# A change to a kernel

A Trainium2 kernel in raw Bass. Each change is traced through the code before it is run; then its result is given, and at the end why.

## The inputs

From the reference program:

~~~python
D_MODEL = 1024
BATCH = 1
SEQ = 256
DEPTH = 2
GRID_W = 64
CTX_LEN = 256
EPS = 1e-6
ROPE_THETA = 10000.0
Q_BLOCK = 128
FOURIER_WIDTH = D_MODEL // 4
FOURIER_GROUPS = 4
FOURIER_GROUP_DIM = FOURIER_WIDTH // FOURIER_GROUPS
DIFF_WIDTH = D_MODEL - FOURIER_WIDTH
DIFF_HEAD_DIM = 64
DIFF_V_DIM = 2 * DIFF_HEAD_DIM
DIFF_HEADS = DIFF_WIDTH // DIFF_V_DIM
IN_WIDTH_EVEN = 3 * DIFF_WIDTH + FOURIER_WIDTH
ATTN_SCALE = DIFF_HEAD_DIM ** -0.5
LAMBDA_STD = 0.1
CONV_WIDTH = 31
D_FF = -(-8 * D_MODEL // (3 * 256)) * 256
HEAD_DIM = 64
CONV_CH = 256
CONV_WIDTH_2 = 3
HGRN_HEADS = 4
HGRN_DK = 64
HGRN_DV = 64
HGRN_QK = HGRN_HEADS * HGRN_DK
HGRN_WIDTH = HGRN_HEADS * HGRN_DV
CHUNK = 64
FOX_HEADS = 8
FOX_WIDTH = FOX_HEADS * HEAD_DIM
MIX_WIDTH = CONV_CH + HGRN_WIDTH + FOX_WIDTH
MIX_IN_SIZES = (CONV_CH, CONV_CH, CONV_CH,
                HGRN_QK, HGRN_QK, HGRN_WIDTH, HGRN_WIDTH,
                FOX_WIDTH, FOX_WIDTH, FOX_WIDTH, FOX_HEADS)
D_FF_2 = 2816
def setup_inputs(seed=0):
    out = dict(first_inputs(seed))
    for name, value in second_inputs(seed + 1).items():
        if name != "x":
            out[name + "_2"] = value
    return out
def setup_inputs(seed=0):
    import zlib
    import numpy as np
    out = dict(_drawn_inputs(seed))
    spreads = {}
    factors = {'ev_lambda_q2': 8.0,
     'od_pw1_b': 6.774,
     'od_dw_b': 3.988,
     'od_ln_b': 5.133,
     'od_pw2_b': 3.319,
     'ffn1_norm_2': 3.728,
     'hgrn_out_gain_2': 7.802,
     'fox_q_gain_2': 8.0,
     'fox_k_gain_2': 8.0,
     'ffn2_norm_2': 5.632}
    for name, (base, spread) in spreads.items():
        noise = np.random.default_rng([zlib.crc32(name.encode()), seed]).standard_normal(out[name].shape)
        drawn = base * np.exp(spread * noise) if base else spread * noise
        out[name] = __import__('jax').numpy.asarray(drawn.astype(out[name].dtype))
    for name, factor in factors.items():
        out[name] = (out[name] * factor).astype(out[name].dtype)
    return out
~~~

## The kernel

This version passes the check below. Parts that the changes do not touch are left out, as marked.

~~~python
from contextlib import ExitStack
import numpy as np
import concourse.bass as bass
from concourse import mybir
F32 = mybir.dt.float32
F32R = mybir.dt.float32r
U8 = mybir.dt.uint8
ALU = mybir.AluOpType
ACT = mybir.ActivationFunctionType
AX = mybir.AxisListType
P = 128
D = 1024
KD = D // P
# ... lines 14 to 16 left out
KF = FF // P
NC = KF // 2
HALF = 256
CH = 2 * HALF
SLAB = 2048
RING = 4
RAW = 5
SCRATCH = 8192
EPS = 1e-6
GRID_W, ROPE_THETA, HD = 64, 10000.0, 64
# ... lines 27 to 36 left out
SHARED = {
# ... lines 38 to 46 left out
    "hg_levels": "hg_q hg_q1 hg_q2",
    "hg_heads": "hg_sum hg_var hg_rstd hg_og hg_normed hg_gated",
# ... lines 49 to 55 stand in the diff
    "exponents": "lam_exp lb_exp",
    "diff_squares": "diff_sq diff_std",
# ... lines 58 to 73 left out
    def up(self, name, key=0, step=1):
        assert (name, key) not in self.table, (name, key)
        shared = SEMAPHORE.get(name, name)
        self.n[shared] = self.n.get(shared, 0) + step
        self.table[name, key] = self.n[shared]
        return self.sem(name), step
    def at(self, name, key=0):
        return self.sem(name), 1 if self.known is None else self.known[name, key]
def row_tiles(w):
# ... lines 83 to 92 stand in the diff
        def parts(slot):
            v = slot[:, :].rearrange("p (k n) -> p k n", k=4)
            return [(v[:, :, 0:HALF], va[:, ks, ca:ca + HALF]), (v[:, :, HALF:CH], vb[:, ks, cb:cb + HALF])]
        add(parts)
    def down_slab(w, s):
        def parts(slot):
# ... lines 99 to 110 stand in the diff
            d = slot[:, :].rearrange("p (k n) -> p k n", k=KD)
            return [(d[:, 4 * h:4 * h + 4, :], v[:, 4 * h:4 * h + 4, c0:c0 + HALF]) for h in range(2)]
        add(parts)
    def ada(l, mod, s):
        first["ada", l, mod, s] = len(slabs)
        v, c0, k0 = row_tiles(A["ada_w"][l, :, :]), mod * D + s // 2 * CH, 4 * (s % 2)
        def parts(slot):
# ... lines 118 to 131 stand in the diff
    first["w_in"] = len(dense)
    for half in range(2):
        for mod in range(2):
            for s in range(2):
                ada(0, mod, 2 * half + s)
        in_slab(0, half)
    for c in (1, 2):
        for half in range(2):
# ... lines 140 to 142 left out
    for c in (2, 3, 4):
        ada(0, c, 0)
        for half in range(2):
            ada(0, c, 1 + half)
            if c < 4:
                in_slab(c + 1, half)
            else:
                down_slab(w_out, DOWN0[half])
# ... lines 151 to 161 stand in the diff
        for kind in ("ffn1", "mix", "ffn2"):
            if kind == "mix":
                w = A["w_mix_in_2"][l, :, :]
                first[f"up{p}"] = len(dense)
# ... lines 166 to 170 left out
                down(f"down{p}", A["w_mix_out_2"][l, :, :])
            else:
                w = A[f"{kind}_w_in_2"][l, :, :]
# ... lines 174 to 192 stand in the diff
def background(jobs):
# ... lines 194 to 196 left out
    it = run()
    def step(n=1):
        for _ in range(n):
            next(it, None)
    return step
def program(nc, A, out, known):
    ctx = ExitStack()
    with ctx:
        counts = Counts(nc, ctx, known)
        up, at = counts.up, counts.at
        used_bytes = [-(-nc.sbuf_base // 32) * 32]
        def tile_at(name, shape, offset, dt=F32):
            return nc.alloc_sbuf_tensor_at(name, list(shape), dt, offset=offset)
# ... lines 210 to 214 left out
        raw = [place(f"raw{r}", [P, SLAB]) for r in range(RAW)]
# ... lines 216 to 228 left out
        GATE = place("GATE", [P, 2, D])
        used_bytes[0] = gate_at + 14592
        IDENT = place("IDENT", [P, P])
        COLS = place("COLS", [P, A["cols"].shape[1]])
        CS = place("CS", [P, KD, 32])
        MODS = place("MODS", [P, 2, 4, KD])
        MODC = place("MODC", [P, 2, KD])
        cst_at = used_bytes[0]
# ... lines 237 to 249 left out
        bank = [ctx.enter_context(nc.psum_tensor(f"bank{b}", [P, 512], F32)) for b in range(8)]
        acc = [[bank[4 + 2 * t + n] for n in range(2)] for t in range(T)]
        tok = [slice(t * P, (t + 1) * P) for t in range(T)]
        ROW = tile_at("ROW", [P, D], gate_at + 8192)
        UROW = tile_at("UROW", [P, T, 2560], ht_at)
# ... lines 255 to 274 left out
        B1 = tile_at("B1", [P, 2 * D], ht_at)
        UR = tile_at("UR", [P, T, D], ht_at + 8192)
        WH = tile_at("WH", [P, 2, D], ht_at + 16384)
        ZR = tile_at("ZR", [P, 4, T, HALF], ht_at + 24576)
        ZI = [tile_at(f"ZI{j}", [P, T, HALF], ht_at + 32768 + 2048 * j) for j in range(2)]
# ... lines 280 to 285 stand in the diff
        TAPW = tile_at("TAPW", [P, HALF], gate_at + 13312)
# ... lines 287 to 322 left out
        vec = A["vec"]
        def col(name, n=KD):
            return COLS[:, vec[name]:vec[name] + n]
        slabs, first, dense = weight_slabs(A)
        quarter_at = {g: key[1:] for key, g in first.items() if key[0] == "ada"}
# ... lines 328 to 339 left out
        def tensor_engine(pe):
# ... lines 341 to 348 left out
            def half_chunk(d, half, groups, signal=True, between=None):
                r = ready(d)
                for k in range(4):
                    if between is not None and k == 2:
                        between()
                    kk = 4 * half + k
# ... lines 355 to 360 left out
            def ada_slab(l, mod, s, b):
                g = first["ada", l, mod, s]
                r = g % RAW
                pe.wait_ge(*at(f"landed{r}", (g, 1)))
                w = raw[r][:, :].rearrange("p (k n) -> p k n", k=4)
                for k in range(4):
                    o = 32 * k
                    last = pe.matmul(b[o:o + 32, :], CS[:, 4 * (s % 2) + k, :], w[:, k, :], start=(s % 2 == 0),
                                     stop=(s % 2 == 1), tile_position=(0, o))
                last.then_inc(*up("ada_used", (l, mod, s)))
            def ada_turn(l, mod, b, halves=(0, 1)):
                pe.wait_ge(*at("row", (l, mod, halves[-1])))
                for h in halves:
                    for k in range(4 * h, 4 * h + 4):
                        last = pe.matmul(b[:, 2 * k:2 * k + 2], ROW[0:98, k * P:(k + 1) * P], SUM[0:98, P:P + 2], start=True,
                                         stop=True)
                if halves[-1] == 1:
                    last.then_inc(*up("ada_turned", (l, mod)))
            def ada_gate(l, mod, h, b):
                pe.wait_ge(*at("row", (l, mod, 1)))
# ... lines 381 to 386 stand in the diff
                    for k in (2 * i, 2 * i + 1):
# ... lines 388 to 391 left out
            def turn_half(mod, h):
                pe.wait_ge(*at("row", (0, mod, h)))
                for k in range(4):
                    kk = 4 * h + k
# ... lines 396 to 677 left out
            def first_chunks(p, between, after):
                d = first[f"up{p}"]
                def products(c, half, t):
                    r = (d + 2 * c + half) % RING
                    for k in range(4):
                        kk = 4 * half + k
                        last = three(bank[2 * c + t][:, :], XTh[:, kk, tok[t]], XTl[:, kk, tok[t]],
                                     hi[r][:, k * CH:(k + 1) * CH], lo[r][:, k * CH:(k + 1) * CH], kk == 0, kk == KD - 1)
                    return last
                pe.wait_ge(*at("xt_hi", (p, 0, 1)))
                pe.wait_ge(*at("xt_lo", (p, 0, 1)))
                for c in range(2):
                    for half in range(2):
                        ready(d + 2 * c + half)
                        products(c, half, 0)
                        if (c, half) == (1, 0):
                            turn(p, 1)
                            after()
                pe.wait_ge(*at("xt_hi", (p, 1, 1)))
                pe.wait_ge(*at("xt_lo", (p, 1, 1)))
                for c in range(2):
                    products(c, 0, 1).then_inc(*up("used", d + 2 * c))
                    if c:
                        between()
                    products(c, 1, 1).then_inc(*up("used", d + 2 * c + 1))
            def x_groups(c):
                return [(bank[2 * (c % 2) + t], XTh, XTl, t) for t in range(T)]
            def ffn(p):
                f, d = FFNS[p], first[f"up{p}"]
                def turn_chunk(c, b):
                    pe.wait_ge(*at("hidden", (f, c, 1)))
                    if c:
                        pe.wait_ge(*at("ht_lo", (f, c - 1)))
                    for k in range(2):
                        for t in range(T):
# ... lines 713 to 742 stand in the diff
                    if c >= 2:
# ... lines 744 to 768 stand in the diff
                pe.wait_ge(*at("o_lo", DOWN0[s]))
# ... lines 770 to 772 left out
            down(0, XTh, XTl, last_pair, DOWN0, before_w_out)
# ... lines 774 to 783 left out
            def inverse(c):
# ... lines 785 to 789 left out
                          start=True, stop=False)
# ... lines 791 to 803 stand in the diff
                    for q in range(4):
                        rows = slice(32 * q, 32 * q + TAPS)
# ... lines 806 to 808 left out
            first_chunks(1, taps, lambda: None)
# ... lines 810 to 826 stand in the diff
            for i in range(4):
# ... lines 828 to 833 left out
            def before_pw2(s):
                pe.wait_ge(*at("ln_hi", s))
# ... lines 836 to 845 stand in the diff
                pe.wait_ge(*at("fox_logf", l))
# ... lines 847 to 860 left out
            def hgrn_products(l, i, lhs, rhs, b):
                for h in range(HG_H):
                    for t in range(T):
                        part = slice((h % 2) * HD, (h % 2 + 1) * HD)
# ... lines 865 to 868 left out
            def hgrn_cross(l, b):
                for h in range(HG_H):
                    part = slice((h % 2) * HD, (h % 2 + 1) * HD)
# ... lines 872 to 1065 left out
        def scalar_engine(act):
# ... lines 1067 to 1074 left out
            def ada_row(l, mod, h, b):
                if h == 0 and (l, mod) != (0, 0):
                    before = ADA[ADA.index((l, mod)) - 1]
                    if before == (0, 1):
                        act.wait_ge(*at("ada_turned", (0, 1, 1)))
                    elif before[1] in (2, 5):
                        act.wait_ge(*at("gate_sum", (*before, 1)))
                    else:
                        act.wait_ge(*at("ada_turned", before))
                act.wait_ge(*at("ada_used", (l, mod, 2 * h + 1)))
# ... lines 1085 to 1090 stand in the diff
            def high(name, i, dst, src, made):
                act.wait_ge(*made)
                act.activation(dst, src, ACT.Copy).then_inc(*up(name, i))
            act.dma_start(COLS[:, :], A["cols"]).then_inc(*up("cols_in", 0, 16))
            act.dma_start(SUM[:, :], A["sum"]).then_inc(*up("small_in", 0, 16))
# ... lines 1096 to 1101 left out
            def squares(n, src, loaded):
                act.wait_ge(*at(loaded))
                for t in range(T):
# ... lines 1105 to 1107 left out
                    act.activation(ST[:, o:o + 1], ST[:, o:o + 1], ACT.Sqrt, scale=1.0 / D,
                                   bias=col("eps", 1)).then_inc(*up("std_in", (n, t)))
# ... lines 1110 to 1275 left out
            def down(p, late, after=None):
                nslab, d = DOWNS[p][0], first[f"down{p}"]
                if p < 9:
                    table(ACT.Sqrt, (p, "sqrt"))
                for s in range(nslab - 3):
                    if late is not None and s == 0:
                        late()
                    split(d + s + RING)
                    if after:
                        after(s)
                rows(p, 0)
                if p < 9:
                    turn(p, 0)
                split(d + nslab - 3 + RING)
                split(d + nslab - 2 + RING)
                if two_first(p):
                    split(d + nslab - 1 + RING)
                rows(p, 1)
            def first_chunk(p):
# ... lines 1295 to 1298 left out
                if p not in SHIFTED:
# ... lines 1300 to 1303 left out
                    act.activation(ST[:, 0:T], ST[:, 0:T], ACT.Sqrt, scale=1.0 / D, bias=col("eps", 1)).then_inc(*up("std2", p))
                if p in FFNS:
                    table(ACT.Silu, (p, "silu"))
                split(d + RING)
            def ffn(p):
                f, d = FFNS[p], first[f"up{p}"]
                def turn_chunk(c, b):
# ... lines 1311 to 1338 stand in the diff
                    for t in range(T):
                        act.activation(SG[:, t, :], bank[2 * (c % 2) + t][:, 0:HALF], ACT.Silu,
                                       scale=1.0 if p in SHIFTED else ST[:, t:t + 1]).then_inc(*up("gated_ffn", (f, c, t)))
                    split(d + 2 * c + 1 + RING)
                if p == 2:
# ... lines 1344 to 1367 stand in the diff
                    first_chunk(1)
# ... lines 1369 to 1373 left out
                else:
                    split(d + 2 * c + RING)
                    if c >= 2:
                        for t in range(T):
                            conv_row(c - 2, t)
# ... lines 1379 to 1391 stand in the diff
            for t in range(T):
# ... lines 1393 to 1398 left out
                act.activation(LN[:, t, 7:8], LN[:, t, 6:7], ACT.Sqrt, scale=1.0 / D,
                               bias=col("eps", 1)).then_inc(*up("ln_std", t))
            table(ACT.Silu, "ln_silu")
            for i in range(4):
                act.wait_ge(*at("ln_turned", i))
                for k in (2 * i, 2 * i + 1):
                    last = act.activation(FULL[:, k, :], bank[i][:, (k % 2) * S:(k % 2 + 1) * S], ACT.Silu,
# ... lines 1406 to 1415 stand in the diff
                act.wait_ge(*at("hg_dec", (l, lv)))
                act.activation(E2[:, :, :], E2[:, :, :], ACT.Exp).then_inc(*up("hg_exp", (l, lv)))
            def fox_key(l, i, b):
                act.wait_ge(*at("fox_turned", (l, 2 + i)))
                act.activation(QKT[:, 4 + 2 * i:6 + 2 * i, :], bank[b][:, :].rearrange("p (k s) -> p k s", k=2),
                               ACT.Identity, scale=col(f"foxk{l}", 1)).then_inc(*up("fox_k", (l, i)))
# ... lines 1422 to 1427 left out
            def fox_softmax(l, i):
                b0 = 2 if i % 2 else 4
                act.wait_ge(*at("fox_low", (l, i)))
                for x in range(2):
                    if i >= 2:
                        act.wait_ge(*at("fox_pturned", (l, i - 2, x)))
                    for t in (1, 0):
                        n, o = (t + 1) * P, 0 if t else 2 * P
                        last = act.activation(FP[i % 2][x][:, o:o + n], bank[b0 + x][:, o:o + n], ACT.Exp,
                                              bias=fox_stat(i, 3 * x + (0 if t else 2), 1), accum_out=fox_stat(i, 6 + 2 * x + t, 1))
# ... lines 1438 to 1559 left out
        def vector_engine(dve):
# ... lines 1561 to 1569 left out
            def ada_mods(l, mod, b):
                n = (0, 1, None, 2, 3)[mod]
                sums = b[:, 0:2 * KD].rearrange("p (k c) -> p k c", c=2)
                o = vec[f"ada_b{l}"] + mod * KD
                bias = COLS[:, o:o + KD]
                dve.wait_ge(*at("ada_turned", (l, mod)))
                dve.tensor_tensor(MODS[:, l, n, :], sums[:, :, 0], bias, ALU.add).then_inc(*up("mods", (l, n, 0)))
                if n % 2:
                    gain = col(f"mix{l}" if n == 1 else f"ffn{l}")
# ... lines 1579 to 1584 stand in the diff
                o = vec["ada_b0"] + mod * KD
                bias = COLS[:, o + 4 * h:o + 4 * h + 4]
                dve.wait_ge(*at("ada_turned", (0, mod, h)))
                dve.tensor_tensor(MODC[:, mod, ks], sums[:, ks, 1], bias, ALU.add).then_inc(*up("modc", (mod, name)))
                dve.tensor_tensor(MODS[:, 0, mod, ks], sums[:, ks, 0], bias, ALU.add).then_inc(*up("mods", (0, mod, name, 0)))
                if mod == 1:
                    dve.wait_ge(*at("mods", (0, mod, name, 0)))
                    dve.scalar_tensor_tensor(out=MODS[:, 0, mod, ks], in0=MODS[:, 0, mod, ks], scalar=1.0, in1=col("mix0")[:, ks],
                                             op0=ALU.add, op1=ALU.mult).then_inc(*up("mods", (0, mod, name, 1)))
# ... lines 1594 to 1600 left out
            def columns_of(name, banks, pairs, gains, shifts, h, l, k0=0, key=lambda i: i, between=None):
                for i in pairs:
# ... lines 1603 to 1613 left out
                    ks = slice(k0 + 2 * i, k0 + 2 * i + 2)
# ... lines 1615 to 1786 left out
            split(d + 13)
# ... lines 1788 to 1793 stand in the diff
                    dve.wait_ge(*at("used", first[f"down{p}"] + DOWNS[p][0] - 1))
                for n in range(2):
                    cols = slice(n * 512, n * 512 + 512)
                    src = sums_of(p)[t][n][:, :]
                    if gate is None:
                        half = 0.5 if DOWNS[p][0] == NC else 1.0
# ... lines 1800 to 1846 left out
            def down(p, late, after=None):
                nslab, d = DOWNS[p][0], first[f"down{p}"]
                for s in range(nslab - 3):
                    if late is not None and s == 0:
                        late()
                    split(d + s + RING)
                    if after:
                        after(s)
                rows(p, 0)
                if p < 9:
                    turn(p, 0)
                if p - 1 in MIXES:
                    rows(p, 1)
                    split(d + nslab - 3 + RING)
                else:
                    split(d + nslab - 3 + RING)
                    split(d + nslab - 2 + RING)
                    rows(p, 1)
            def first_chunk(p):
# ... lines 1866 to 1874 left out
                split(d + RING)
            def ffn(p, during=None):
                f, d = FFNS[p], first[f"up{p}"]
                def turn_chunk(c, b):
# ... lines 1879 to 1887 stand in the diff
                        if p not in SHIFTED:
                            dve.wait_ge(*at("rstd2", p))
# ... lines 1890 to 1896 stand in the diff
                        dve.wait_ge(*at("gated_ffn", (f, c, t)))
                        if p in SHIFTED:
                            last = dve.tensor_tensor(HID[:, t, :], SG[:, t, :], b[:, HALF:CH], ALU.mult)
                        else:
                            last = dve.scalar_tensor_tensor(out=HID[:, t, :], in0=b[:, HALF:CH], scalar=ST[:, t:t + 1],
# ... lines 1902 to 1915 stand in the diff
            def multiply(c):
# ... lines 1917 to 1934 left out
            for c in range(4):
# ... lines 1936 to 1945 left out
                for t in range(T):
                    b = bank[2 * (c % 2) + t]
                    dve.tensor_tensor(SG[:, t, :], b[:, HALF:CH], B1[:, gs], ALU.add).then_inc(*up("biased", (c, t, 0)))
                    dve.tensor_tensor(HID[:, t, :], b[:, 0:HALF], B1[:, cs], ALU.add).then_inc(*up("biased", (c, t, 1)))
                for t in range(T):
                    dve.wait_ge(*at("sigmoid", (c, t)))
                    dve.wait_ge(*at("biased", (c, t, 1)))
# ... lines 1953 to 1958 stand in the diff
                dve.wait_ge(*at("conv_row", (3, t)))
                dve.tensor_reduce(LN[:, t, 4:5], LN[:, t, 0:4], AX.X, ALU.add).then_inc(*up("ln_sum", t))
                dve.wait_ge(*at("ln_sum", t))
                dve.tensor_scalar(LN[:, t, 5:6], LN[:, t, 4:5], -1.0 / D, None, ALU.mult).then_inc(*up("ln_mean", t))
# ... lines 1963 to 1968 left out
                                  ALU.mult).then_inc(*up("ln_normed", t))
# ... lines 1970 to 1976 stand in the diff
            def bounds():
                l0, l1 = col("lb0", 2), col("lb1", 2)
# ... lines 1979 to 2248 left out
        def gpsimd_engine(pool):
            pool.memset(CS[:, :, :], 0.0).then_inc(*up("cs_zero"))
            pool.wait_ge(*at("used", first["w_in"] + 9))
            pool.memset(WB[:, :, :], 0.0).then_inc(*up("wb_zero"))
            pool.wait_ge(*at("wb_zero"))
            for g in range(4):
# ... lines 2255 to 2260 stand in the diff
            pool.dma_start(TAPD[:, :, :], A["tap_turns"]).then_inc(*up("tap_in", 4, 16))
            pool.dma_start(FWD[:, :, :, :, :], A["forward"]).then_inc(*up("conv_const", 0, 16))
            pool.dma_start(INV[:, :, :], A["inverse"]).then_inc(*up("conv_const", 1, 16))
            pool.wait_ge(*at("added", (1, 1)))
            for h in range(2):
                pool.dma_start(B1[:, h * D:(h + 1) * D],
                               A["od_pw1_b"][0, h * D:(h + 1) * D].partition_broadcast(P)).then_inc(*up("conv_in", h, 16))
            pool.dma_start(B2[:, :], A["od_pw2_b"][0, :].partition_broadcast(P)).then_inc(*up("conv_in", 2, 16))
# ... lines 2269 to 2303 left out
        def sync_engine(sp):
            for g, (_, parts) in enumerate(slabs):
                r = g % RAW
# ... lines 2307 to 2313 stand in the diff
                for n, (dst, src) in enumerate(parts(raw[r])):
                    sp.dma_start(dst, src).then_inc(*up(f"landed{r}", (g, n), 16))
            for t in range(T):
                sp.wait_ge(*at("added", (9, t)))
                sp.dma_start(out[0, tok[t], :], X[:, t, :]).then_inc(*up("stored", t, 16))
            sp.wait_ge(*at("stored", 1))
# ... lines 2320 to 2370 left out
    row = np.repeat(np.arange(rows, dtype=np.float32), GRID_W)
    colm = np.tile(np.arange(GRID_W, dtype=np.float32), rows)
    half = HD // 2
# ... lines 2374 to 2385 left out
    parts, vec, n = [], {}, 0
# ... lines 2387 to 2390 left out
        vec[name] = n
# ... lines 2392 to 2407 left out
    bias = np.asarray(inputs["od_dw_b"])[0].reshape(1, 4, 1, HALF)
# ... lines 2409 to 2414 left out
    small, vec = columns(inputs)
# ... lines 2416 to 2418 left out
    for _ in range(2):
# ... lines 2420 to 2423 left out
            aps[name.partition("_")[2]] = nc.dram_tensor(name, a.shape, mybir.dt.from_np(a.dtype), kind="ExternalInput").ap()
# ... lines 2425 to 2428 left out
~~~

## The check

Each version is built for the chip and then run in the instruction-level simulator with its race detector on. The run must end, and the outputs must be finite and agree with the reference within bounds. A version can fail by a data race, a semaphore race, a deadlock, NaN or inf, wrong values, a read of memory that it has not written, or a refusal by the build. The simulator fills memory that was never written with NaN and refuses most reads of bytes that still belong to an earlier tile.

## Change 1, to the kernel above

~~~diff
--- before.py
+++ after.py
@@ -49,7 +49,7 @@
     "fox_gates": "fox_abs fox_1e fox_logf fox_bias fox_c",
     "fox_scales": "fox_sum fox_var fox_rstd fox_normed",
     "fox_statistics": "fox_max fox_low fox_inv",
-    "modulations": "mods modc",
+    "modulations": "mods modc ada_part gate_full",
     "down_parts": "down_bias down_gated",
     "hg_decays": "hg_dec hg_tail",
     "row_squares": "sq sq2 sq_in std std2",
@@ -83,10 +83,20 @@
     return w.rearrange("(k p) n -> p k n", p=P)
 def weight_slabs(A):
     slabs, first, dense = [], {}, []
+    up0 = 2 * len(COLS5) + len(DOWN0)
+    down1 = up0 + 2 * NC
+    up1 = down1 + NC
+    up2 = up1 + 8 + 4
+    behind = {down1 + s + RING: units for s, units in enumerate(DOWN_ADA)}
+    behind.update({up1 + 2 * c + RING: units for c, units in enumerate(CONV_ADA)})
+    for d, p in ((up0, 0), (up2, 2)):
+        behind.update({d + 2 * c + 1 + RING: units for c, units in enumerate(FFN_ADA[p])})
     def add(parts, split=True):
         slabs.append((len(dense) if split else None, parts))
         if split:
             dense.append(len(slabs) - 1)
+            for unit in behind.get(len(dense) - 1, ()):
+                ada(*unit)
     def up_slab(wa, ca, wb, cb, half):
         va, vb = row_tiles(wa), row_tiles(wb)
         ks = slice(4 * half, 4 * half + 4)
@@ -99,12 +109,10 @@
             d = slot[:, :].rearrange("p (k n) -> p k n", k=2)
             return [(d[:, k, :], w[(2 * s + k) * P:(2 * s + k + 1) * P, :]) for k in range(2)]
         add(parts)
-    def down(name, w, after=None, ahead=()):
+    def down(name, w):
         first[name] = len(dense)
         for s in range(w.shape[0] // (2 * P)):
             down_slab(w, s)
-            for unit in ahead if s == 0 else after[s - 1] if after else ():
-                ada(*unit)
     def wide_slab(w, c0):
         v = row_tiles(w)
         def parts(slot):
@@ -118,14 +126,11 @@
             d = slot[:, :].rearrange("p (k n) -> p k n", k=4)
             return [(d[:, 2 * h:2 * h + 2, :], v[:, k0 + 2 * h:k0 + 2 * h + 2, c0:c0 + CH]) for h in range(2)]
         add(parts, False)
-    def chunks(name, n, wa, ca, wb, cb, width=HALF, after=None):
+    def chunks(name, n, wa, ca, wb, cb, width=HALF):
         first[name] = len(dense)
         for c in range(n):
             for half in range(2):
                 up_slab(wa, ca + c * width, wb, cb + c * width, half)
-                if after and half == 0 and c:
-                    for unit in after[c - 1]:
-                        ada(*unit)
     def in_slab(c, half):
         w, (a, b) = A["ev_w_in"][0, :, :], COLS5[c]
         up_slab(w, a, w, b, half)
@@ -151,11 +156,11 @@
         ada(0, c, 3)
     for s in DOWN0[2:]:
         down_slab(w_out, s)
-    chunks("up0", NC, A["ffn_w1"][0, :, :], 0, A["ffn_w3"][0, :, :], 0, after=FFN_ADA[0])
-    down("down1", A["ffn_w2"][0, :, :], after=DOWN_ADA, ahead=FFN_ADA[0][NC - 1])
-    chunks("up1", 4, A["od_pw1_w"][0, :, :], 0, A["od_pw1_w"][0, :, :], D, after=CONV_ADA)
-    down("down2", A["od_pw2_w"][0, :, :], after=[CONV_ADA[3], [], [], []])
-    chunks("up2", NC, A["ffn_w1"][1, :, :], 0, A["ffn_w3"][1, :, :], 0, after=FFN_ADA[2])
+    chunks("up0", NC, A["ffn_w1"][0, :, :], 0, A["ffn_w3"][0, :, :], 0)
+    down("down1", A["ffn_w2"][0, :, :])
+    chunks("up1", 4, A["od_pw1_w"][0, :, :], 0, A["od_pw1_w"][0, :, :], D)
+    down("down2", A["od_pw2_w"][0, :, :])
+    chunks("up2", NC, A["ffn_w1"][1, :, :], 0, A["ffn_w3"][1, :, :], 0)
     down("down3", A["ffn_w2"][1, :, :])
     p = 3
     for l in range(2):
@@ -174,19 +179,25 @@
                 chunks(f"up{p}", NC, w, 0, w, FF)
                 p += 1
                 down(f"down{p}", A[f"{kind}_w_out_2"][l, :, :])
+    assert (first["up0"], first["down1"], first["up1"], first["up2"]) == (up0, down1, up1, up2)
     return slabs, first, dense
 COLS5 = [(0, HALF), (512, 2304), (768, 1024), (1280, 1536), (1792, 2048)]
 MIX_COLS = [(768, 1024), (1792, 2048), (2304, 2560), (0, 512), (2816, 3072), (256, 1280)]
 MIX_LAST = 1536
 DOWN0 = (3, 0, 1, 2)
 _QUARTERS = iter([(l, m, s) for l, m in ((0, 5), (1, 0), (1, 1), (1, 3), (1, 4), (1, 2), (1, 5)) for s in range(4)])
-FFN_ADA = {0: [[next(_QUARTERS) for _ in range(n)] for n in (1, 1, 2, 1, 1, 2, 1, 1, 2, 2, 0)]}
-DOWN_ADA = [[next(_QUARTERS) for _ in range(n)] for n in (1, 1, 0, 1, 1, 1, 1, 0, 0, 0, 0)]
-CONV_ADA = [[next(_QUARTERS)] for _ in range(4)]
+FFN_ADA = {0: [[next(_QUARTERS) for _ in range(n)] for n in (1, 1, 1, 2, 1, 1, 2, 1, 1, 2, 1)]}
+DOWN_ADA = [[next(_QUARTERS) for _ in range(n)] for n in (1, 1, 1, 1, 1, 1, 1, 1, 0, 0, 0)]
+CONV_ADA = [[next(_QUARTERS) for _ in range(n)] for n in (0, 1, 1, 0)]
 FFN_ADA[2] = [[next(_QUARTERS) for _ in range(n)] for n in (0, 1, 0, 1, 0, 1, 0, 1, 0, 0, 0)]
+ADA_HALVES = [(l, m, h) for l, m in ((0, 5), (1, 0), (1, 1), (1, 3), (1, 4), (1, 2), (1, 5)) for h in range(2)]
+def halves_of(units):
+    done = [(l, m, s // 2) for l, m, s in units if s % 2]
+    return [u for u in done if u[1] in (2, 5)], [u for u in done if u[1] not in (2, 5)]
 ADA = [(0, m) for m in range(6)] + [(1, m) for m in (0, 1, 3, 4, 2, 5)]
 DOWNS = [(4, 0), (NC, 1), (4, 0), (NC, 1), (NC, None), (4, None), (NC, None), (NC, None), (4, None), (NC, None)]
 SHIFTED = {0: (0, 2), 1: (1, 0), 2: (1, 2)}
+FFN_GATE = {0: (0, 5), 2: (1, 5)}
 FFNS = {0: 0, 2: 1, 3: 2, 5: 3, 6: 4, 8: 5}
 MIXES = {4: 0, 7: 1}
 GAINS = {3: "ffn1_0", 4: "mix2_0", 5: "ffn2_0", 6: "ffn1_1", 7: "mix2_1", 8: "ffn2_1"}
@@ -280,6 +291,7 @@
         ZP = [tile_at(f"ZP{j}", [P, T, HALF], ht_at + 36864 + 2048 * j) for j in range(2)]
         B2 = tile_at("B2", [P, D], ht_at + 40960)
         CV = tile_at("CV", [P, T, D], tmp_at)
+        ONES = tile_at("ONES", [P, P], cst_at + 4096)
         FWD = tile_at("FWD", [P, T, T, 2, FREQ], cst_at)
         INV = tile_at("INV", [P, 2, P], cst_at + 2624)
         TAPD = tile_at("TAPD", [P, 2, FREQ], gate_at + 12288)
@@ -381,6 +393,22 @@
                 pe.wait_ge(*at("bias", (l, mod)))
                 pe.matmul(b[:, :], SUM[0:99, 0:P], ROW[0:99, h * 512:(h + 1) * 512], start=True,
                           stop=True).then_inc(*up("gate_sum", (l, mod, h)))
+            def half_gate(l, mod, h, b):
+                pe.wait_ge(*at("ones"))
+                pe.wait_ge(*at("ada_part", (l, mod, h, KD - 1)))
+                pe.matmul(b[:, :], ONES[:, :], ROW[:, h * 512:(h + 1) * 512], start=True,
+                          stop=True).then_inc(*up("gate_sum", (l, mod, h)))
+            def half_turn(l, mod, h, b):
+                shifts = [u for u in ADA_HALVES if u[1] not in (2, 5)]
+                i = shifts.index((l, mod, h))
+                if i:
+                    pl, pm, ph = shifts[i - 1]
+                    pe.wait_ge(*at("mods", (pl, pm, ph, "full")))
+                pe.wait_ge(*at("ones"))
+                pe.wait_ge(*at("ada_part", (l, mod, h, KD - 1)))
+                for k in range(4 * h, 4 * h + 4):
+                    last = pe.matmul(b[:, 2 * k:2 * k + 2], ROW[:, k * P:(k + 1) * P], ONES[:, 0:2], start=True, stop=True)
+                last.then_inc(*up("ada_turned", (l, mod, h)))
             def columns_of(name, rows, banks, n):
                 for i in range(n // 2):
                     b = bank[banks[i]]
@@ -713,30 +741,16 @@
                             last = pe.transpose(b[:, k * S + t * P:k * S + (t + 1) * P], HID[:, t, k * P:(k + 1) * P],
                                                 IDENT[:, :])
                     last.then_inc(*up("hid_turned", (f, c)))
-                def ada_after(c):
-                    for l, mod, s in FFN_ADA[p][c - 1] if c else ():
-                        if s == 3 and mod == 5:
-                            pe.wait_ge(*at("xt_lo", (p, 1, 1)))
-                            ada_gate(l, mod, 0, bank[5])
-                            ada_gate(l, mod, 1, bank[6])
-                        elif s == 3:
-                            if mod == 1:
-                                pe.wait_ge(*at("mods", (1, 0, 0)))
-                            else:
-                                pe.wait_ge(*at("gate", (0, 5, 1)))
-                            ada_turn(l, mod, bank[6])
-                    for l, mod, s in FFN_ADA[p][c]:
-                        if s == 2:
-                            pe.wait_ge(*at("row", (l, mod, 0)))
-                        elif s == 0 and mod == 5:
-                            pe.wait_ge(*at("added", (p, 1)))
-                        elif s == 0:
-                            pe.wait_ge(*at("row", {0: (0, 5, 1), 1: (1, 0, 1), 3: (1, 1, 1)}[mod]))
-                        ada_slab(l, mod, s, bank[7])
+                def ada_sums(c):
+                    gates, shifts = halves_of(FFN_ADA[p][c - 2])
+                    for l, mod, h in gates:
+                        pe.wait_ge(*(at("added", (p, 1)) if h else at("xt_lo", (p, 1, 1))))
+                        half_gate(l, mod, h, bank[5 + h])
+                    for l, mod, h in shifts:
+                        pe.wait_ge(*at("added", (p, 1)))
+                        half_turn(l, mod, h, bank[7])
                 if normed_first(p):
-                    first_chunks(p, lambda: turn_chunk(0, bank[4]), lambda: ada_after(0) if p in SHIFTED else None)
-                    if p in SHIFTED:
-                        ada_after(1)
+                    first_chunks(p, lambda: turn_chunk(0, bank[4]), lambda: None)
                 else:
                     first_chunk(p)
                 for c in range(2 if normed_first(p) else 1, NC):
@@ -744,25 +758,20 @@
                         pe.wait_ge(*at("hidden", (f, c - 2, 1)))
                     half_chunk(d + 2 * c, 0, x_groups(c))
                     turn_chunk(c - 1, bank[4])
+                    if p in SHIFTED:
+                        ada_sums(c)
                     half_chunk(d + 2 * c + 1, 1, x_groups(c))
-                    if p in SHIFTED:
-                        ada_after(c)
                 pe.wait_ge(*at("ht_lo", (f, NC - 2)))
                 def late():
                     turn_chunk(NC - 1, bank[2])
                     pe.wait_ge(*at("ht_lo", (f, NC - 1)))
                 def ada_in_down(s):
-                    for l, mod, q in DOWN_ADA[s - 1] if s else ():
-                        if q == 3:
-                            if mod == 4:
-                                pe.wait_ge(*at("mods", (1, 2, 0)))
-                            ada_turn(l, mod, bank[1])
-                    for l, mod, q in DOWN_ADA[s]:
-                        if q in (0, 2):
-                            pe.wait_ge(*at("row", (1, 3, 1) if q == 0 else (l, mod, 0)))
-                        ada_slab(l, mod, q, bank[0])
+                    for l, mod, h in halves_of(FFN_ADA[0][NC - 2 + s] if s < 2 else DOWN_ADA[s - 2])[1]:
+                        half_turn(l, mod, h, bank[1])
+                if p in SHIFTED:
+                    pe.wait_ge(*at("gate_full", (*FFN_GATE[p], 1)))
                 if p == 0:
-                    pe.wait_ge(*at("mods", (1, 1, 1)))
+                    pe.wait_ge(*at("mods", (1, 1, 0, "full")))
                 down(p + 1, HTh, HTl, late, after=ada_in_down if p == 0 else None)
             def before_w_out(s):
                 pe.wait_ge(*at("o_hi", DOWN0[s]))
@@ -791,13 +800,7 @@
                 pe.wait_ge(*at("conv_zi", c))
                 pe.matmul(bank[6][:, :], INV[0:FREQ, 1, :], ZI[c % 2][0:FREQ, :, :].rearrange("p o n -> p (o n)"),
                           start=False, stop=True).then_inc(*up("conv_rows", c))
-            def conv_ada(c):
-                for l, mod, q in CONV_ADA[c]:
-                    if q == 2:
-                        pe.wait_ge(*at("row", (l, mod, 0)))
-                    ada_slab(l, mod, q, bank[7])
             d = first["up1"]
-            pe.wait_ge(*at("mods", (1, 3, 1)))
             def taps():
                 pe.wait_ge(*at("tap_in", 4))
                 for cs in range(2):
@@ -810,17 +813,14 @@
             for c in range(1, 4):
                 if c == 1:
                     pe.wait_ge(*at("tap_row", 3))
-                    conv_ada(0)
                     forward(0)
                     continue
                 pe.wait_ge(*at("biased", (c - 2, 1, 1)))
-                conv_ada(c - 1)
                 half_chunk(d + 2 * c, 0, x_groups(c))
                 inverse(c - 2)
                 forward(c - 1)
                 half_chunk(d + 2 * c + 1, 1, x_groups(c))
             inverse(2)
-            conv_ada(3)
             forward(3)
             inverse(3)
             pe.wait_ge(*at("biased", (3, 1, 1)))
@@ -836,10 +836,10 @@
                 pe.wait_ge(*at("ln_lo", s))
             def gate_here():
                 pe.wait_ge(*at("ln_silu", 1))
-                ada_gate(1, 2, 0, bank[0])
-                ada_gate(1, 2, 1, bank[1])
+                for h in range(2):
+                    half_gate(1, 2, h, bank[h])
             pe.wait_ge(*at("conv_row", (3, 1)))
-            pe.wait_ge(*at("row", (1, 2, 1)))
+            pe.wait_ge(*at("mods", (1, 4, 1, "full")))
             down(2, XTh, XTl, gate_here, before=before_pw2)
             ffn(2)
             def fox_decay(l):
@@ -1085,6 +1085,9 @@
                 act.activation(ROW[0:98, h * CH:(h + 1) * CH], b[0:98, :], ACT.Copy).then_inc(*up("row", (l, mod, h)))
             def gate_bias(l, mod):
                 act.dma_start(ROW[98:99, :], A["ada_b"][l:l + 1, mod * D:(mod + 1) * D]).then_inc(*up("bias", (l, mod), 16))
+            def bias_rows(l, mod):
+                act.dma_start(GATE[:, int(mod == 5), :],
+                              A["ada_b"][l, mod * D:(mod + 1) * D].partition_broadcast(P)).then_inc(*up("bias", (l, mod), 16))
             def ada_gate(l, mod, h, b):
                 act.wait_ge(*at("gate_sum", (l, mod, h)))
                 act.activation(GATE[:, int(mod == 5), h * 512:(h + 1) * 512], b[:, :], ACT.Copy).then_inc(*up("gate", (l, mod, h)))
@@ -1311,28 +1314,19 @@
                     act.wait_ge(*at("hid_turned", (f, c)))
                     act.activation(HTh[:, 2 * c:2 * c + 2, :], b[:, :].rearrange("p (k s) -> p k s", k=2),
                                    ACT.Copy).then_inc(*up("ht_hi", (f, c)))
-                def ada_after(c):
-                    for l, mod, s in FFN_ADA[p][c - 1] if c else ():
-                        if s == 3 and mod == 5:
-                            ada_gate(l, mod, 0, bank[5])
-                            ada_gate(l, mod, 1, bank[6])
-                            if l == 0:
-                                gate_bias(1, 2)
-                    for l, mod, s in FFN_ADA[p][c]:
-                        if s % 2:
-                            ada_row(l, mod, s // 2, bank[7])
                 for c in range(NC):
                     if c == 0:
                         first_chunk(p)
                         if p not in SHIFTED:
                             act.wait_ge(*at("rstd2", p))
                         if p == 0:
-                            gate_bias(0, 5)
+                            bias_rows(0, 5)
+                            act.wait_ge(*at("added", (0, 1)))
+                            bias_rows(1, 2)
                         elif p == 2:
-                            gate_bias(1, 5)
+                            act.wait_ge(*at("added", (1, 1)))
+                            bias_rows(1, 5)
                     else:
-                        if p in SHIFTED:
-                            ada_after(c - 1)
                         split(d + 2 * c + RING)
                         turn_chunk(c - 1, bank[4])
                     act.wait_ge(*at("used", d + 2 * c + 1))
@@ -1344,24 +1338,14 @@
                     act.wait_ge(*at("added", (p, 1)))
                     act.dma_start(GATE[:, 0, :], A["final_g"].partition_broadcast(P)).then_inc(*up("final_in", 0, 16))
                 def late():
-                    if p in SHIFTED:
-                        ada_after(NC - 1)
                     turn_chunk(NC - 1, bank[2])
-                def ada_in_down(s):
-                    for l, mod, q in DOWN_ADA[s]:
-                        if q % 2:
-                            ada_row(l, mod, q // 2, bank[0])
-                down(p + 1, late, ada_in_down if p == 0 else None)
+                down(p + 1, late)
             down(0, None)
             ffn(0)
             def conv_row(c, t):
                 act.wait_ge(*at("conv_rows", c))
                 act.activation(CV[:, t, c * HALF:(c + 1) * HALF], bank[6][:, t * HALF:(t + 1) * HALF], ACT.Copy,
                                accum_out=LN[:, t, c:c + 1]).then_inc(*up("conv_row", (c, t)))
-            def conv_ada(c):
-                for l, mod, q in CONV_ADA[c]:
-                    if q % 2:
-                        ada_row(l, mod, q // 2, bank[7])
             d = first["up1"]
             for c in range(4):
                 if c == 0:
@@ -1379,13 +1363,10 @@
                 for t in range(T):
                     act.wait_ge(*at("biased", (c, t, 0)))
                     act.activation(SG[:, t, :], SG[:, t, :], ACT.Sigmoid).then_inc(*up("sigmoid", (c, t)))
-                if c:
-                    conv_ada(c - 1)
                 split(d + 2 * c + 1 + RING)
             table(ACT.Sqrt, "ln_sqrt")
             for t in range(T):
                 conv_row(2, t)
-            conv_ada(3)
             for t in range(T):
                 conv_row(3, t)
             junk2 = FULL[:, 0:4, :].rearrange("p k s -> p (k s)")
@@ -1406,10 +1387,7 @@
                                           scale=col("od_ln_g")[:, k:k + 1], bias=col("od_ln_b")[:, k:k + 1])
                 last.then_inc(*up("ln_silu", i))
                 high("ln_hi", i, XTh[:, 2 * i:2 * i + 2, :], FULL[:, 2 * i:2 * i + 2, :], at("ln_silu", i))
-            def gate_here():
-                for h in range(2):
-                    ada_gate(1, 2, h, bank[h])
-            down(2, gate_here)
+            down(2, None)
             ffn(2)
             def hgrn_exp(l, lv):
                 E2 = (EX, TM)[lv % 2]
@@ -1579,6 +1557,46 @@
                     dve.wait_ge(*at("mods", (l, n, 0)))
                     dve.scalar_tensor_tensor(out=MODS[:, l, n, :], in0=MODS[:, l, n, :], scalar=1.0, in1=gain, op0=ALU.add,
                                              op1=ALU.mult).then_inc(*up("mods", (l, n, 1)))
+            def ada_quarter(l, mod, s):
+                g, h = first["ada", l, mod, s], s // 2
+                w = raw[g % RAW][:, :].rearrange("p (k n) -> p k n", k=4)
+                part = ROW[:, h * CH:(h + 1) * CH]
+                dve.wait_ge(*at(f"landed{g % RAW}", (g, 1)))
+                if s % 2 == 0:
+                    i = ADA_HALVES.index((l, mod, h))
+                    if i < 2:
+                        dve.wait_ge(*at("ada_turned", (0, 4)))
+                    else:
+                        before = ADA_HALVES[i - 2]
+                        dve.wait_ge(*at("gate_sum" if before[1] in (2, 5) else "ada_turned", before))
+                for k in range(4):
+                    kk = 4 * (s % 2) + k
+                    if kk == 0:
+                        m = dve.tensor_scalar(part, w[:, k, :], CS[:, kk, 0:1], None, ALU.mult)
+                    else:
+                        dve.wait_ge(*at("ada_part", (l, mod, h, kk - 1)))
+                        m = dve.scalar_tensor_tensor(out=part, in0=w[:, k, :], scalar=CS[:, kk, 0:1], in1=part, op0=ALU.mult,
+                                                     op1=ALU.add)
+                    m.then_inc(*up("ada_part", (l, mod, h, kk)))
+            def half_mods(l, mod, h, b):
+                n, ks = (0, 1, None, 2, 3)[mod], slice(4 * h, 4 * h + 4)
+                sums = b[:, 0:2 * KD].rearrange("p (k c) -> p k c", c=2)
+                o = vec[f"ada_b{l}"] + mod * KD
+                bias = COLS[:, o + 4 * h:o + 4 * h + 4]
+                dve.wait_ge(*at("ada_turned", (l, mod, h)))
+                if n % 2 == 0:
+                    dve.tensor_tensor(MODS[:, l, n, ks], sums[:, ks, 0], bias, ALU.add).then_inc(*up("mods", (l, mod, h, "full")))
+                    return
+                gain = col(f"mix{l}" if n == 1 else f"ffn{l}")
+                dve.tensor_tensor(MODS[:, l, n, ks], sums[:, ks, 0], bias, ALU.add).then_inc(*up("mods", (l, mod, h, "sum")))
+                dve.wait_ge(*at("mods", (l, mod, h, "sum")))
+                dve.scalar_tensor_tensor(out=MODS[:, l, n, ks], in0=MODS[:, l, n, ks], scalar=1.0, in1=gain[:, ks], op0=ALU.add,
+                                         op1=ALU.mult).then_inc(*up("mods", (l, mod, h, "full")))
+            def half_gate(l, mod, h, b):
+                part = GATE[:, int(mod == 5), h * 512:(h + 1) * 512]
+                dve.wait_ge(*at("bias", (l, mod)))
+                dve.wait_ge(*at("gate_sum", (l, mod, h)))
+                dve.tensor_tensor(part, b[:, :], part, ALU.add).then_inc(*up("gate_full", (l, mod, h)))
             def first_mods(mod, h):
                 name, ks, b = ("first", "second")[h], slice(4 * h, 4 * h + 4), bank[2 + mod]
                 sums = b[:, 0:2 * KD].rearrange("p (k c) -> p k c", c=2)
@@ -1788,6 +1806,8 @@
             o_low(2)
             def residual(p, t):
                 gate = DOWNS[p][1]
+                if p in (1, 2, 3) and t == 0:
+                    dve.wait_ge(*at("gate_full", ((None, (0, 5), (1, 2), (1, 5))[p] + (1,))))
                 if t == 0:
                     dve.wait_ge(*at("summed", p))
                 else:
@@ -1879,9 +1899,11 @@
                     src = b[:, :].rearrange("p (k s) -> p k s", k=2)
                     low("ht_lo", (f, c), HTl[:, 2 * c:2 * c + 2, :], src, HTh[:, 2 * c:2 * c + 2, :], at("ht_hi", (f, c)))
                 def ffn_mods(c):
-                    for l, mod, s in FFN_ADA[p][c - 2] if c > 1 else ():
-                        if s == 3 and mod not in (2, 5):
-                            ada_mods(l, mod, bank[6])
+                    gates, shifts = halves_of(FFN_ADA[p][c - 2])
+                    for l, mod, h in gates:
+                        half_gate(l, mod, h, bank[5 + h])
+                    for l, mod, h in shifts:
+                        half_mods(l, mod, h, bank[7])
                 for c in range(NC):
                     if c == 0:
                         first_chunk(p)
@@ -1890,7 +1912,7 @@
                     else:
                         split(d + 2 * c + RING)
                         turn_chunk(c - 1, bank[4])
-                        if p in SHIFTED:
+                        if p in SHIFTED and c >= 2:
                             ffn_mods(c)
                     for t in range(T):
                         b = bank[2 * (c % 2) + t]
@@ -1902,14 +1924,18 @@
                                                             in1=SG[:, t, :], op0=ALU.mult, op1=ALU.mult)
                         last.then_inc(*up("hidden", (f, c, t)))
                     split(d + 2 * c + 1 + RING)
+                    if p in SHIFTED:
+                        for unit in FFN_ADA[p][c]:
+                            ada_quarter(*unit)
                 if during is not None:
                     during()
                 def late():
                     turn_chunk(NC - 1, bank[2])
                 def ada_in_down(s):
-                    for l, mod, q in DOWN_ADA[s - 1] if s else ():
-                        if q == 3:
-                            ada_mods(l, mod, bank[1])
+                    for l, mod, h in halves_of(FFN_ADA[0][NC - 2 + s] if s < 2 else DOWN_ADA[s - 2])[1]:
+                        half_mods(l, mod, h, bank[1])
+                    for unit in DOWN_ADA[s]:
+                        ada_quarter(*unit)
                 down(p + 1, late, ada_in_down if p == 0 else None)
             down(0, None)
             ffn(0)
@@ -1953,6 +1979,8 @@
                     dve.tensor_tensor(UR[:, t, cs], HID[:, t, :], SG[:, t, :], ALU.mult).then_inc(*up("gated", (c, t)))
                 if c:
                     split(d + 2 * c + RING)
+                for unit in CONV_ADA[c]:
+                    ada_quarter(*unit)
             multiply(3)
             split(d + 7 + RING)
             for t in range(T):
@@ -1970,7 +1998,10 @@
             for i in range(4):
                 low("ln_lo", i, XTl[:, 2 * i:2 * i + 2, :], FULL[:, 2 * i:2 * i + 2, :], XTh[:, 2 * i:2 * i + 2, :],
                     at("ln_hi", i))
-            down(2, lambda: None)
+            def gate_here():
+                for h in range(2):
+                    half_gate(1, 2, h, bank[h])
+            down(2, gate_here)
             def final_here():
                 dve.wait_ge(*at("final_in"))
             ffn(2, final_here)
@@ -2255,6 +2286,7 @@
                 o = (g % 2) * HD
                 pool.dma_start(WB[o:o + HD, g // 2, o:o + HD], A["ev_fourier_w"][0, g, :, :]).then_inc(*up("four_w", g, 16))
             pool.wait_ge(*at("o_full", 3))
+            pool.memset(ONES[:, :], 1.0).then_inc(*up("ones"))
             for q in range(4):
                 pool.dma_start(TAPW[32 * q:32 * q + TAPS, :],
                                A["od_dw_w"][0, :, q * HALF:(q + 1) * HALF]).then_inc(*up("tap_in", q, 16))
@@ -2307,7 +2339,11 @@
                 if g >= RAW:
                     freed = slabs[g - RAW][0]
                     if freed is None:
-                        sp.wait_ge(*at("ada_used", quarter_at[g - RAW]))
+                        l, mod, s = quarter_at[g - RAW]
+                        if (l, mod, s // 2) in ADA_HALVES:
+                            sp.wait_ge(*at("ada_part", (l, mod, s // 2, 4 * (s % 2) + 3)))
+                        else:
+                            sp.wait_ge(*at("ada_used", (l, mod, s)))
                     else:
                         sp.wait_ge(*at("hi", freed))
                         sp.wait_ge(*at("lo", freed))
~~~

### Trace

1. Hunks, in order.
- SHARED: `modulations` also carries `ada_part` and `gate_full`.
- `weight_slabs`: background quarters are placed by dense index through `behind`; `after` and `ahead` go.
- Schedules: new counts in `FFN_ADA`, `DOWN_ADA`, `CONV_ADA`; new `ADA_HALVES`, `halves_of`, `FFN_GATE`.
- New tile `ONES` at `cst_at + 4096`.
- Tensor engine: `half_gate` and `half_turn` over ROW and ONES into banks 5, 6, 7, 1 and 0; background `ada_slab` calls go.
- Scalar engine: `bias_rows` loads the bias into GATE rows by DMA on `bias`; row copies and gate copies go.
- Vector engine: `ada_quarter`, `half_mods`, `half_gate`, and a `gate_full` wait in `residual`.
- GpSimd: memset of ONES. Sync: slots of moved quarters are freed by `ada_part`.

2. Slab order. `up0 = 2*5 + 4 = 14`, `down1 = 36`, `up1 = 47`, `up2 = 59`. FFN chunk c puts quarters behind dense 14+2c+5, from 19 to 39; down step s uses 40+s, up to 50; conv uses 51+2c; the second FFN starts at 64. No key collides, so `update` loses nothing. The Vector engine runs `split(d + 2 * c + 1 + RING)`, then the quarters; in down it runs `split(d + s + RING)`, then `after(s)`; in conv it runs `split(d + 2 * c + RING)`, then `CONV_ADA[c]`. Each consumer order equals the load order.

3. Counts: 14 in FFN 0, 8 in down, 2 in conv, 4 in FFN 2 make 28 = 7*4. Down's Vector loop runs `nslab - 3 = 8` steps, enough for the eight nonempty entries. Numbering quarters 0 to 27, FFN 0 holds 0; 1; 2; 3,4; 5; 6; 7,8; 9; 10; 11,12; 13.

4. Does ROW get overwritten before its product reads it? `before = ADA_HALVES[i - 2]` is the same half of ROW. First trips: (0,5,0) waits `ada_turned` (0,4). (1,0,0), quarter 4 at c=3, waits `gate_sum` (0,5,0); that comes from quarter 1, done at c=1, issued at c=3. Middle: (1,3,0), quarter 12 at c=9, waits (1,1,0), whose quarter 9 at c=7 is turned at c=9. Down: (1,3,1) starts at s=0 and waits (1,1,1), turned at s=0; (1,2,0) starts at s=6 and waits (1,4,0), turned at s=5. Conv c=1 waits (1,4,1), turned at s=7. Last: (1,5,0) waits `gate_sum` (1,2,0) from down 2. Every producer is reached earlier in Tensor order, so neither an overwrite nor a cycle appears.

5. Vector chains: each k from 1 on waits `ada_part` kk-1 before reading `part`, as a same-engine read after write needs. Operands are fp32 SBUF tiles and a [P,1] scalar from CS. `half_mods` waits "sum" before its second operation. `modulations` is incremented by Vector work alone in the printed lines.

6. Slot release: Sync waits `ada_part` with index `4 * (s % 2) + 3`, the quarter's last k=3 operation. That is the last read of the slot. Quarters of (0,0) to (0,4) keep `ada_used`, which the Tensor engine still increments. This closes.

7. Banks. `acc` is 4,5 for t=0 and 6,7 for t=1. `half_gate` h=0 writes bank 5 after `xt_lo` (p,1,1); h=1 writes bank 6 after `added` (p,1); turns write bank 7 after `added` (p,1). Successive turns wait the previous `mods` "full". Before down 1 reuses banks 4 to 7, the Tensor engine waits `gate_full` (0,5,1) and `mods` (1,1,0,"full"). In down the turns use bank 1, last read for hidden chunk 10. Whether `late` comes before `after(0)` in the Tensor engine's down is left out.

8. ONES. `pool.memset(ONES...)` follows `o_full` 3, and both products wait `ones`. FWD and INV end at 2624+1024 = 3648 bytes, below 4096. Other tenants of that area are left out.

9. Does CS column 0 give the same value as the old rows? The old `mods` also took column 0 of the sums, but SUM's contents are left out. Bias is added once: rows 0 to 127 are summed by ONES, and the bias comes from GATE or COLS.

10. GATE lifetime. `bias_rows(0, 5)` fills GATE index 1. `bias_rows(1, 2)` fills index 0 after `added` (0,1), so residual 0 has finished with it. `bias_rows(1, 5)` fills index 1 after `added` (1,1). `residual` waits `gate_full` h=1 before using each gate. The bytes are ordered, provided the `bias` wait really proves landing.

11. Does it? The printed `up` keeps one count per semaphore name, not per key. With the earlier gate (0,2) at 16, which the retained `gate_bias` implies, (0,5) gives 32, (1,2) gives 48 and (1,5) gives 64. The base does not matter; only the adjacency does. The Scalar queue now holds:
`bias_rows(0, 5)`
`act.wait_ge(*at("added", (0, 1)))`
`bias_rows(1, 2)`
Between the two DMAs the only wait is on a Vector residual that does not depend on the first DMA. By then `first_chunk(0)` has been issued and that residual is normally over, so the wait holds back nothing. Both DMAs can be in flight on `bias`.

12. The consumer of the first is `dve.wait_ge(*at("bias", (l, mod)))` in `half_gate(0, 5, 0)` at c=3, threshold 32. With the semaphore at 16, (0,5) may have contributed 10 and (1,2) 6, and the wait passes with part of GATE index 1 unwritten. The Trainium skill (DMA: Bandwidth & Descriptors) describes this case: completion is not FIFO per issuing engine, and two DMAs in flight on one semaphore can fill each other's count.

13. Is there a hidden order? Before the change, `gate_bias(1, 2)` stood after both `ada_gate` calls of (0,5). Those waited `gate_sum`, and the Tensor engine had waited `bias` (0,5), so the first had landed. The hunk removed that chain. `added` (0,1) is residual 0, fed by gate (0,2). No printed wait on `bias` (0,5) precedes the second issue. The suspicion stands.

14. The other pair: `bias_rows(1, 5)` waits only `added` (1,1), but it stands in Scalar's `ffn(2)`, after down 2. Its `first_chunk(2)` work needs residual 2, and residual 2 waits `gate_full` (1,2,1), which follows the `bias` (1,2) wait. That pair is ordered.

15. Weighing. Slab order, ROW reuse, slot release and the printed bank waits close. The open fault is the `bias` threshold for (0,5), which increments of (1,2) can also meet; it holds on every schedule as a missing order, whichever DMA lands first. A data race on GATE index 1 would be its consequence, so the semaphore race should be reported first. The remaining doubt is whether the detector treats DMAs of one queue as finishing in order, and what the omitted lines of CS and the `cst_at` area hold. The forecast is a semaphore race on `bias`.

Verdict before the run: it fails with a semaphore race (chance of passing: 17 in 100).

### Result

The version failed with a semaphore race.

~~~text
SemaphoreRace: DVE (I-11538) waits for semaphore $128 bias >= 32, which can be met by Activation (I-9453) (incremented it to 32) and also by Activation (I-9455) (incremented it to 48): on hardware the wait may pass after either.
~~~

## Trying a fix

Steps 11 to 13 found it. DVE's `bias >= 32` is the wait for (0, 5); I-9453 is that DMA, and I-9455, reaching 48, is (1, 2). The repair must make Scalar observe 32 before issuing (1, 2). Waiting there for `gate_full` would deadlock Scalar at chunk 0.

~~~diff
--- before.py
+++ after.py
@@ -1323,4 +1323,5 @@
                             bias_rows(0, 5)
                             act.wait_ge(*at("added", (0, 1)))
+                            act.wait_ge(*at("bias", (0, 5)))
                             bias_rows(1, 2)
                         elif p == 2:
~~~

Every increment of (1, 2) now follows the full 32 counted for (0, 5), so it cannot stand in for a missing part of it. The first DMA needs nothing from later Scalar work, so no cycle arises, and no count or space changes. The remaining risk is a second fault hidden behind the first, in the left-out tenants of `cst_at` or the order of `late` and `after` in Tensor's `down`. That lowers the chance only moderately. Chance of passing: 77 in 100.

The patched version passed the check.

The run confirms that one added wait closes the reported race and that no second fault of the checked kinds shows in the simulator; the patched version was not run on a chip. It cures the fault: the second DMA is issued only after the first has landed. It gives up the overlap of those two loads and holds the Scalar queue meanwhile. The "must" before the run is too strict: a semaphore per gate, in `bias_rows` and the Vector engine's `half_gate`, would also keep (1, 2) out of the count for (0, 5), and the rule equally allows (1, 2) to be issued in a later chunk, after both Vector waits for (0, 5).

## Why change 1 failed

The deciding rule is that, where two DMAs increment one semaphore, an increment which a `>=` wait did not count must be ordered after that wait or after the increments it counted. The DMA page of the Trainium skill gives the reason: completion is not FIFO per issuing engine. Before the change, both Scalar `ada_gate` calls of (0, 5) stood ahead of `gate_bias(1, 2)` and supplied that order. A chip could otherwise add into GATE rows whose bias has not fully landed.

The trace in hindsight. The forecast was right, and by the right cause. Step 11 decided it, and steps 12 and 13 named the consumer and the removed chain correctly. The message bears out the base of 16; that it comes from the retained `gate_bias` rests on left-out calls. The result settles step 15's doubt whether the detector trusts DMAs of one queue to finish in order, as far as the count on `bias` goes: for this wait it does not. Step 14 leans partly on left-out lines of `first_chunk`. The doubts of steps 7, 8 and 9 (position of `late`, other tenants of that area, contents of SUM and CS) are answered for the simulator only, by the patched version, which keeps those lines.

To carry over. When a change removes or moves waits between two DMAs that increment one semaphore, check for each wait on the first one's count that the second is still ordered after that wait or after the increments that it counts; otherwise a threshold for the first can be met by the second.
